# A change to a kernel

A Trainium2 kernel in raw Bass. Each change is traced through the code before it is run; then its result is given, and at the end why.

## The inputs

From the reference program:

~~~python
D_MODEL = 1024
BATCH = 1
SEQ = 256
DEPTH = 2
CHUNK = 64
N_MEM = 256
NORM_EPS = 1e-6
NEG_BIG = -1e30
GATE_CLIP = 60.0
MIX_WIDTH = D_MODEL
POOL_WIDTH = MIX_WIDTH // 2
POOL_WINDOWS = (2, 4, 8, 16)
POOL_GROUPS = len(POOL_WINDOWS)
POOL_GROUP_DIM = POOL_WIDTH // POOL_GROUPS
REC_WIDTH = MIX_WIDTH - POOL_WIDTH
REC_EXPAND = 128
REC_HEADS = REC_WIDTH // REC_EXPAND
REC_HEAD_DIM = REC_WIDTH // REC_HEADS
ATT_HEADS = 16
ATT_HEAD_DIM = MIX_WIDTH // ATT_HEADS
BAND_CHUNKS = 8
BAND = (BAND_CHUNKS + 1) * CHUNK
REL_CLIP = 256
MEM_HEADS = 4
MEM_HEAD_DIM = D_MODEL // MEM_HEADS
FF_DIM = 4 * D_MODEL
N_EVEN = (DEPTH + 1) // 2
N_ODD = DEPTH // 2
N_A_LAYERS = DEPTH // 2
N_B_LAYERS = DEPTH - N_A_LAYERS
HEAD_DIM = 64
SB_HEADS = D_MODEL // HEAD_DIM
SWA_Q_HEADS = D_MODEL // HEAD_DIM
SWA_KV_HEADS = 4
SWA_GROUP = SWA_Q_HEADS // SWA_KV_HEADS
WINDOW = 128
Q_BLOCK = 128
D_FF = 2816
ROPE_THETA = 10000.0
RMS_EPS = 1e-6
FFN_RES_SCALE = 0.5
def setup_inputs(seed=0):
    out = dict(first_inputs(seed))
    for name, value in second_inputs(seed + 1).items():
        if name != "x":
            out[name + "_2"] = value
    return out
def setup_inputs(seed=0):
    import zlib
    import numpy as np
    out = dict(_drawn_inputs(seed))
    spreads = {}
    factors = {'rec_out_gain': 2.774,
     'rel_bias': 4.163,
     'ffn1_norm_2': 8.0,
     'mix_norm_2': 8.0,
     'ffn2_norm_2': 8.0,
     'kv_norm_2': 8.0,
     'swa_sinks_2': 200.0,
     'final_norm_2': 23.749}
    for name, (base, spread) in spreads.items():
        noise = np.random.default_rng([zlib.crc32(name.encode()), seed]).standard_normal(out[name].shape)
        drawn = base * np.exp(spread * noise) if base else spread * noise
        out[name] = __import__('jax').numpy.asarray(drawn.astype(out[name].dtype))
    for name, factor in factors.items():
        out[name] = (out[name] * factor).astype(out[name].dtype)
    return out
~~~

## The kernel

This version passes the check below. Parts that the changes do not touch are left out, as marked.

~~~python
from contextlib import ExitStack
import numpy as np
import concourse.bass as bass
from concourse import mybir
P = 128
S = 256
TB = S // P
D = 1024
KT = D // P
CH = 256
RAW = 3
RING = 3
# ... lines 13 to 19 left out
LEVELS = (64, 32, 16, 8, 4, 2, 1)
# ... lines 21 to 36 left out
def constants():
# ... lines 38 to 43 left out
    for m in LEVELS:
# ... lines 45 to 65 left out
    for b in range(TB):
        qq = q[b][:, None]
        kk = tok[None, :]
        seen = slice(0, (b + 1) * P)
# ... lines 70 to 89 left out
def build(nc, a, out):
# ... lines 91 to 100 left out
    def sem(name):
        return ctx.enter_context(nc.semaphore(name))
    with ctx:
# ... lines 104 to 110 left out
        at_h, at_l, mem_h, mem_l = (t[:, :, i, :] for t in (at_hl, mem_hl) for i in range(2))
        hid_h = sb("hid_h", [P, 3, 2 * S], f32r)
        hid_l = sb("hid_l", [P, 3, 2 * S], f32r)
# ... lines 114 to 121 left out
        Y = ctx.enter_context(nc.psum_tensor("Y", [P, 4, 512], f32))
# ... lines 123 to 129 left out
        def tiles(ap, n):
            return ap.rearrange("p (a b) -> p a b", a=n)
        room(0, 0)
        u_t, f_t, v_t, g_t = (tiles(room(TB * 512), TB) for _ in range(4))
        q_d, k_d = (tiles(room(4 * S), 4) for _ in range(2))
        fall = [room(4 * S) for _ in range(2)]
# ... lines 136 to 138 left out
        span_c = room(len(LEVELS) * P)
        pair_c = room(len(LEVELS) * P)
        after_c = room(P)
        upto_c = room(P)
# ... lines 143 to 148 left out
        flat = "p a b -> p (a b)"
        pool_c = [both[0].rearrange(flat), fall[0]]
        pooled = both[1]
        mem_x = tiles(arena[:, 4 * TB * 512:4 * TB * 512 + TB * D], TB)
        exp_f = k_d.rearrange(flat)
        soft_f = fall[1]
# ... lines 155 to 189 left out
        up_used = sem("up_used")
        y_ready = sem("y_ready")
        squared = sem("squared")
        guessed = sem("guessed")
        x_ready = sem("x_ready")
        xn_ready = sem("xn_ready")
        xt_ready = sem("xt_ready")
        at_hi = sem("at_hi")
        at_lo = sem("at_lo")
        first_gain_in, first_ones_set, first_gain_ready = sem("first_gain_in"), sem("first_ones_set"), sem("first_gain_ready")
        half_in = [sem(f"half_in{i}") for i in range(HALVED)]
        half_hi, half_lo = sem("half_hi"), sem("half_lo")
        gains_in = [sem(f"gains_in{i}") for i in range(2)]
        gate_summed, up_summed = sem("gate_summed"), sem("up_summed")
        front_ready, front_turned, front_hi = sem("front_ready"), sem("front_turned"), sem("front_hi")
        hid_hi = sem("hid_hi")
        hid_lo = sem("hid_lo")
        act_seq = sem("act_seq")
        dve_seq = sem("dve_seq")
        tokens_in = [sem(f"tokens_in{b}") for b in range(TB)]
# ... lines 210 to 215 stand in the diff
        bias_in = [sem(f"bias_in{i}") for i in range(2)]
        lb_shifted, lb_exp = sem("lb_shifted"), sem("lb_exp")
        clipped, gates_exp, lb_scaled = sem("clipped"), sem("gates_exp"), sem("lb_scaled")
        gates_ln, keys_ready, decays_ready = sem("gates_ln"), sem("keys_ready"), sem("decays_ready")
        keys_shared, keys_exp = sem("keys_shared"), sem("keys_exp")
        keys_turned, keys_copied = sem("keys_turned"), sem("keys_copied")
        gated = sem("gated")
        pool_ready, pool_copied = sem("pool_ready"), sem("pool_copied")
        mix_ready, mix_hi, mix_lo = sem("mix_ready"), sem("mix_hi"), sem("mix_lo")
        level_sum, level_exp, level_both = sem("level_sum"), sem("level_exp"), sem("level_both")
        level_score, level_used = sem("level_score"), sem("level_used")
        rec_ready, rec_squared, rec_meaned = sem("rec_ready"), sem("rec_squared"), sem("rec_meaned")
        rec_guessed, rec_normed, rec_turned = sem("rec_guessed"), sem("rec_normed"), sem("rec_turned")
        rec_hi, rec_lo = sem("rec_hi"), sem("rec_lo")
        scores_ready = sem("scores_ready")
        scores_scaled = sem("scores_scaled")
        scores_max = sem("scores_max")
        probs_ready = sem("probs_ready")
        probs_scaled = sem("probs_scaled")
        probs_turned = sem("probs_turned")
# ... lines 236 to 256 left out
        def wide_col(name, l, c):
            part, first = c % 2 * 512, c // 2 * 512
            return weight(name, l)[part:part + 512, first:first + 512].rearrange("(k p) n -> p k n", p=P)
# ... lines 260 to 266 left out
        def by_parts(name):
            return [(name, 0, 4 * "qkv".index(part[0]) + int(part[1]), "N" if part[0] == "v" else "T", "at") for part in PARTS]
# ... lines 269 to 282 left out
        even_to = [wide(g_t, 0), wide(g_t, 1), None, f_t, None, u_t, halves(q_d, 0), halves(q_d, 1), None, v_t]
        qkv_to = [wide(vt, int(part[1])) if part[0] == "v" else halves(qT if part[0] == "q" else kT, int(part[1])) for part in PARTS]
# ... lines 285 to 341 left out
        before, so_far = [], dict(norm=0, rms=0, xn=0, turned=0, x=0, y=0, chunk=0, copied=0, hid=0,
                                  hid_hi=0, up=0, head=0, ctx=0, rot=0, front=0, summed=0)
        for s in net:
            before.append((s, Counts(**so_far)))
            for k, v in counts(s).items():
                so_far[k] += v
        N_CHUNKS = so_far["chunk"]
        REL_TURNS, GLU_TURNS = (N_REL - 2) // 3, (N_GLU - 2) // 2
        gain_done = []
        for s, at in before:
            if s[0] in ("post", "meanwhile"):
                gain_done.append((x_ready, at.x + TB))
            if s[0] in ("norm", "even_cols", "meanwhile"):
                gain_done.append((xn_ready, at.xn + TB))
        def behind_post(at):
            return Counts(at.norm + 1, at.rms + 1, at.xn, at.turned, at.x + 2, at.y, at.chunk, at.copied, at.hid,
                          at.hid_hi, at.up, at.head, at.ctx, at.rot, at.front, at.summed)
        SEEN_BLOCKS = ((0, P), (P, SEEN))
        def backwards(ap):
            return ap.rearrange("p (a b) -> p a b", b=P)[:, :, ::-1]
        def stick_bank(h):
            return C[:, h % 4, :]
        def halves_of(pair):
# ... lines 365 to 370 stand in the diff
        def part_bank(i):
            return Y[:, i % 2, :]
        def att_bank(p):
            return Y[:, 2 + p % 2, 0:S] if p < 5 else C[:, (p - 5) % 2, 0:S]
        def ctx_bank(kind, i):
            if kind == "mem":
                return Y[:, i, :] if i < 2 else C[:, i - 2, :]
        block = ctx.enter_context(nc.Block())
        @block.sync
        def _(sp):
            def load(src, slot, at, first=False):
                if not first:
                    sp.wait_ge(lo_split, at - RAW + 1)
                sp.dma_start(raw[:, slot, :].rearrange("p (k n) -> p k n", k=src.shape[1]), src) \
                    .then_inc(loaded[slot], 16)
            def load_halves(src, n):
                to = raw[:, n, :].rearrange("p (k n) -> p k n", k=KT)
                sp.dma_start(to[:, 0:4, :], src[:, 0:4, :]).then_inc(half_in[n], 16)
                sp.dma_start(to[:, 4:8, :], src[:, 4:8, :]).then_inc(loaded[n], 16)
            sp.dma_start(first_row, gain_rows[0][None, :]).then_inc(first_gain_in, 16)
# ... lines 391 to 441 left out
        def _(pool):
# ... lines 443 to 454 left out
            for s, at in before:
# ... lines 456 to 462 left out
                if s[0] == "even_cols":
# ... lines 464 to 468 left out
                    for to, src in ((og, a["rec_out_gain"][0].partition_broadcast(P)),
                                    (pool_w, a["pool_w"][0].rearrange("g c d -> c g d")),
                                    (pscale, a["pool_scale_by_group"]), (after_c, a["after"]), (upto_c, a["upto"]),
                                    (span_c, a["span"]), (pair_c, a["pair"])):
                        pool.dma_start(to, src).then_inc(even_in, 16)
# ... lines 474 to 482 left out
                elif s[0] == "att" and s[1] == "band":
# ... lines 484 to 486 left out
                    table = a["rel_reversed"]
                    def load_bias(p):
# ... lines 489 to 492 left out
                        for q, keys in ((0, S), (64, 192)):
                            src = bass.AP(table.tensor, first + q, [[1, 64], [2 * REL + 1, 2], [1, keys]])
# ... lines 495 to 514 left out
        def _(act):
# ... lines 516 to 522 left out
            def hi(n, t=None):
# ... lines 524 to 529 left out
                nc.scalar.activation(w_hi[:, n % RING, :], raw[:, n % RAW, :], ACT.Copy).then_inc(hi_split, 1)
            def hi_front(n):
                act.wait_ge(half_in[n], 16)
                nc.scalar.activation(w_hi[:, n, 0:1024], raw[:, n, 0:1024], ACT.Copy).then_inc(half_hi, 1)
            def hi_back(n):
                act.wait_ge(loaded[n], 16)
                nc.scalar.activation(w_hi[:, n, 1024:2048], raw[:, n, 1024:2048], ACT.Copy).then_inc(hi_split, 1)
            def guess(src, b, at, shift=0):
# ... lines 538 to 543 left out
                nc.scalar.activation(stat[:, 2, j:j + 1], stat[:, 1, j:j + 1], ACT.Exp, scale=-0.5).then_inc(guessed, 1)
# ... lines 545 to 555 left out
            def norm_hi(to, at, banks, blocks=range(TB)):
                for b in blocks:
                    for h in range(2):
                        act.wait_ge(xt_ready, at.turned + 2 * b + h + 1)
                        nc.scalar.activation((mem_h if to == "mem" else at_h)[:, 4 * h:4 * h + 4, b * P:(b + 1) * P],
                                             tiles(banks[:, 2 * b + h, :], 4), ACT.Copy).then_inc(at_hi, 1)
# ... lines 562 to 584 left out
            def norm(to, at, double, behind_rows):
                norm_guess(to, at, behind_rows)
                if double:
                    act.wait_ge(kdup_ready, 1)
                    nc.scalar.activation(kdup, C[:, 2:4, :].rearrange("p a (b c) -> p (a b) c", b=2), ACT.Copy) \
# ... lines 590 to 606 left out
            def copied(i, specs, to, at):
                if specs[i][3] == "W":
                    if to[i] is not None:
                        first = (i - 1) % 4
                        act.wait_ge(chunk_done, at.chunk + i + 1)
                        nc.scalar.activation(to[i], C[:, first:first + 2, :], ACT.Copy).then_inc(cols_copied, 2)
                    return
                act.wait_ge(chunk_done, at.chunk + i + 1)
                f = ACT.Silu if specs is even_cols and i < 2 else ACT.Copy
                src = Y[:, 2, :] if specs is even_cols and i == 0 else C[:, i % 4, :]
                nc.scalar.activation(to[i], tiles(src, 2), f).then_inc(cols_copied, 1)
            def part_copied(i, kind, at):
                act.wait_ge(chunk_done, at.chunk + i + 1)
                to, src, size = qkv_to[i], tiles(part_bank(i), 2), 64 ** -0.5 if PARTS[i][0] == "q" else 1.0
                if kind == "band" and PARTS[i][0] == "q":
                    to, src = backwards(to.rearrange(flat)), tiles(part_bank(i), 4)
                nc.scalar.activation(to, src, ACT.Copy, scale=size).then_inc(cols_copied, 1)
# ... lines 624 to 640 left out
            def kv_cols_(to, at):
                for i in range(2):
# ... lines 643 to 646 left out
                    nc.scalar.activation(to[i], tiles(Y[:, 3 * i, :], 2), ACT.Copy).then_inc(cols_copied, 1)
# ... lines 648 to 650 left out
            def front_out(at):
                act.wait_ge(front_turned, at.front + 1)
                return nc.scalar.activation(hid_h[:, 0, :], Y[:, 2, :], ACT.Copy)
            def relu_ff(at, same):
                n = at.chunk
                def units(j, t=None):
# ... lines 657 to 661 left out
                    nc.scalar.activation(hid_h[:, j % 3, :], relu[j % 3], ACT.Square).then_inc(hid_hi, 1)
# ... lines 663 to 671 left out
                def two(j, t=None):
# ... lines 673 to 675 left out
                with nc.scalar.Fori(0, REL_TURNS, 2) as t:
                    for j in range(1, 7):
                        two(j, t)
                for j in range(1 + 3 * REL_TURNS, N_REL - 1):
                    two(j)
# ... lines 681 to 704 left out
            def contexts(i, at, kind):
# ... lines 706 to 709 left out
                if kind == "mem":
                    nc.scalar.activation(at_h[:, 2 * i:2 * i + 2, :], tiles(ctx_bank(kind, i), 2), ACT.Copy).then_inc(ctx_hi, 1)
                elif kind == "band":
                    nc.scalar.activation(tiles(att_pair(0, i), 2), backwards(att_bank(i)), ACT.Copy).then_inc(ctx_hi, 1)
                else:
                    nc.scalar.activation(att_pair(0, i), att_bank(i), ACT.Copy).then_inc(ctx_hi, 1)
            def softmax(heads, at):
                h0 = at.head
                for i in range(heads + 4):
                    if i < heads:
# ... lines 720 to 722 left out
                        for b in range(TB):
                            j = 2 * i + b
                            last = nc.scalar.activation(pr[i % 3][:, b * S:(b + 1) * S], C[:, i % 2, b * S:(b + 1) * S], ACT.Exp,
                                                        bias=a_stat[:, 0, j:j + 1], scale=0.0625, accum_out=a_stat[:, 1, j:j + 1])
                        last.then_inc(probs_ready, 1)
                    if 2 <= i < heads + 2:
# ... lines 729 to 732 left out
                        nc.scalar.activation(pT[k % 2], C[:, 2 + k % 2, :], ACT.Copy).then_inc(probs_copied, 1)
                    if i >= 3 and i - 3 < heads:
                        contexts(i - 3, at, "mem")
            def exps(kind, p, at):
# ... lines 737 to 741 left out
                for h in (2 * p, 2 * p + 1):
                    for b, (first, end) in enumerate(SEEN_BLOCKS):
                        j = 2 * h + b
                        last = nc.scalar.activation(pair_pr[p % 3][:, h % 2, first:end], seen[h % 4][:, first:end], ACT.Exp,
                                                    bias=a_stat[:, 0, j:j + 1], accum_out=a_stat[:, 1, j:j + 1])
                    if kind == "swa" and h % 2 == 1:
                        last = nc.scalar.activation(a_stat[:, 3, 4 * p:4 * p + 4], a_stat[:, 3, 4 * p:4 * p + 4], ACT.Exp)
                    last.then_inc(probs_ready, 1)
            def swa(to, at):
                n = at.chunk
                def query(c):
                    act.wait_ge(chunk_done, n + c + 1)
                    nc.scalar.activation(to[c], tiles(part_bank(c), 2), ACT.Copy).then_inc(cols_copied, 1)
# ... lines 755 to 781 left out
            def softplus(p):
                for h in (2 * p, 2 * p + 1):
                    act.wait_ge(folded, h + 1)
                    nc.scalar.activation(band_sc[h % 4], band_sc[h % 4], ACT.Exp, scale=-1.0).then_inc(fold_exp, 1)
# ... lines 786 to 788 left out
            def weights(p):
                for h in (2 * p, 2 * p + 1):
# ... lines 791 to 793 left out
                    nc.scalar.activation(head_pT[h % 4], stick_bank(h)[:, 0:SEEN], ACT.Exp).then_inc(weights_ready, 1)
# ... lines 795 to 804 left out
                    if j - 1 in SCORES_BEHIND:
                        if kind == "band":
                            exps("band", SCORES_BEHIND[j - 1], at)
                        else:
                            softplus(SCORES_BEHIND[j - 1])
                    hi(at.chunk + j + AHEAD)
            def even_cols_(specs, to, at):
                f = f_t.rearrange(flat)
                for i in range(len(specs)):
                    hi(at.chunk + i + AHEAD)
                    copied(i, specs, to, at)
                    if i == 1:
                        exp_and_ln()
                        act.wait_ge(lb_shifted, 1)
                        nc.scalar.activation(not_lb, lb, ACT.Exp).then_inc(lb_exp, 1)
                        norm_guess("mem", at)
                    elif i == 4:
                        norm_hi("mem", at, Y)
                        act.wait_ge(clipped, 1)
                        again(nc.scalar.activation(soft_f, f, ACT.Abs))
                        again(nc.scalar.activation(soft_f, soft_f, ACT.Exp, scale=-1.0))
# ... lines 826 to 831 stand in the diff
                        act.wait_ge(pool_ready, 1)
                        nc.scalar.activation(pooled, Y[:, 2:4, :].rearrange("p a (b c) -> p (a b) c", b=2), ACT.Copy) \
                            .then_inc(pool_copied, 1)
                    elif i == 8:
                        act.wait_ge(lb_scaled, 1)
                        nc.scalar.activation(xn[:, 0, :], xn[:, 0, :], ACT.Ln, bias=1.0).then_inc(gates_ln, 1)
                        act.wait_ge(keys_turned, 1)
                        for b in range(TB):
                            last = nc.scalar.activation(k_d[:, :, b * P:(b + 1) * P], tiles(Y[:, b, :], 4), ACT.Copy)
                        last.then_inc(keys_copied, 1)
                        act.wait_ge(mix_ready, 1)
                        for g in range(4):
                            last = nc.scalar.activation(hid_pairs[0][:, g, :], Y[:, 2 + g // 2, g % 2 * S:(g % 2 + 1) * S], ACT.Copy,
# ... lines 845 to 856 stand in the diff
                last.then_inc(rec_squared, 1)
                act.wait_ge(rec_meaned, 1)
                again(nc.scalar.activation(h_stat[:, 1, :], h_stat[:, 0, :], ACT.Ln, bias=eps[:, 0:1], scale=1.0 / P))
                nc.scalar.activation(h_stat[:, 2, :], h_stat[:, 1, :], ACT.Exp, scale=-0.5).then_inc(rec_guessed, 1)
                hi(at.chunk + AHEAD)
                for b in range(TB):
                    act.wait_ge(rec_turned, b + 1)
                    nc.scalar.activation(at_h[:, 4:8, b * P:(b + 1) * P], tiles(C[:, b, :], 4), ACT.Copy).then_inc(rec_hi, 1)
                hi(at.chunk + 1 + AHEAD)
            act.wait_ge(setup, 1)
            exp_and_ln()
            for i, (s, at) in enumerate(before):
                behind = net[i - 2 if net[i - 1][0] == "add" else i - 1][0] in ("rows", "att", "swa", "relu_ff", "swiglu")
                if s == ("norm", "same") or s[0] == "post" and net[i + 1] == ("norm", "ahead"):
                    continue
                elif s == ("norm", "ahead") and net[i - 1][0] == "post":
                    post_ahead(before[i - 1][1], at)
                elif s == ("norm", "ahead"):
                    add_ahead(at)
                elif s[0] == "norm":
# ... lines 877 to 903 left out
        def _(dve):
# ... lines 905 to 910 left out
            def lo(n, t=None):
# ... lines 912 to 914 left out
                V.tensor_tensor(w_lo[:, n % RING, :], raw[:, n % RAW, :], w_hi[:, n % RING, :].bitcast(f32),
                                ALU.subtract).then_inc(lo_split, 1)
            def lo_front(n):
                dve.wait_ge(half_hi, n + 1)
                V.tensor_tensor(w_lo[:, n, 0:1024], raw[:, n, 0:1024], w_hi[:, n, 0:1024].bitcast(f32),
                                ALU.subtract).then_inc(half_lo, 1)
            def lo_back(n):
                dve.wait_ge(hi_split, n + 1)
                V.tensor_tensor(w_lo[:, n, 1024:2048], raw[:, n, 1024:2048], w_hi[:, n, 1024:2048].bitcast(f32),
                                ALU.subtract).then_inc(lo_split, 1)
# ... lines 925 to 929 left out
            def rms(b, at, shift):
                j = 2 * at.rms + b
                guess, v4, part, r = (stat[:, k, j:j + 1] for k in (2, 3, 4, 6))
                dve.wait_ge(guessed, j + 1 + shift)
                again(V.scalar_tensor_tensor(part, guess, v4, guess, ALU.mult, ALU.mult))
                again(V.scalar_tensor_tensor(r, part, 3.0, guess, ALU.add, ALU.mult))
            def scaled(src, b, at, same=False, shift=0):
# ... lines 937 to 941 left out
                if at.norm == 0:
                    dve.wait_ge(first_gain_ready, 1)
                    return V.scalar_tensor_tensor(xn[:, b, :], src, stat[:, 6, j:j + 1], Y[:, 0:2, :].rearrange(flat), ALU.mult, ALU.mult)
# ... lines 945 to 950 left out
            def norm_lo(to, at, banks, blocks=range(TB), some=range(2)):
                h, l = (mem_h, mem_l) if to == "mem" else (at_h, at_l)
                for b in blocks:
                    for k in some:
                        dve.wait_ge(at_hi, at.turned + 2 * b + k + 1)
                        part = (slice(None), slice(4 * k, 4 * k + 4), slice(b * P, (b + 1) * P))
                        V.tensor_tensor(l[part], tiles(banks[:, 2 * b + k, :], 4), h[part].bitcast(f32),
                                        ALU.subtract).then_inc(at_lo, 1)
# ... lines 959 to 974 left out
            def post_scale(b, at, shift=0):
                again(scaled(Y[:, 2 * b:2 * b + 2, :].rearrange(flat), b, at, shift=shift))
# ... lines 977 to 1011 left out
            def add(factor, at, blocks=range(TB)):
                for b in blocks:
# ... lines 1014 to 1017 left out
                    V.scalar_tensor_tensor(x[:, b, :], Y[:, 2 * b:2 * b + 2, :].rearrange(flat), factor, x[:, b, :],
# ... lines 1019 to 1022 left out
            def front_out(at, turned_hi, count):
                dve.wait_ge(turned_hi, count)
                V.tensor_tensor(hid_l[:, 0, :], Y[:, 2, :], hid_h[:, 0, :].bitcast(f32), ALU.subtract).then_inc(hid_lo, 1)
            def relu_ff(at):
                n = at.chunk
                def units(j, t=None):
# ... lines 1029 to 1031 left out
                    V.tensor_tensor(hid_l[:, j % 3, :], full[j % 3], hid_h[:, j % 3, :].bitcast(f32),
                                    ALU.subtract).then_inc(hid_lo, 1)
# ... lines 1034 to 1038 left out
                def two(j, t=None):
# ... lines 1040 to 1042 left out
                with nc.vector.Fori(0, REL_TURNS, 2) as t:
                    for j in range(1, 7):
                        two(j, t)
                for j in range(1 + 3 * REL_TURNS, N_REL - 1):
                    two(j)
            def swiglu(at):
                n = at.chunk
                def units(j, t=None):
# ... lines 1051 to 1057 left out
                    V.tensor_tensor(hid_h[:, j % 2, :], up, relu[j % 2], ALU.mult).then_inc(up_used, 1)
                    dve.wait_ge(up_used, step(2, at.up + j))
                    V.tensor_tensor(hid_l[:, j % 2, :], full[j % 2], hid_h[:, j % 2, :].bitcast(f32),
                                    ALU.subtract).then_inc(hid_lo, 1)
# ... lines 1062 to 1087 left out
            def contexts(i, at, kind):
                dve.wait_ge(ctx_hi, at.ctx + i + 1)
                if kind == "mem":
                    V.tensor_tensor(at_l[:, 2 * i:2 * i + 2, :], tiles(ctx_bank(kind, i), 2),
                                    at_h[:, 2 * i:2 * i + 2, :].bitcast(f32), ALU.subtract).then_inc(ctx_lo, 1)
                elif kind == "band":
                    V.tensor_tensor(tiles(att_pair(1, i), 2), backwards(att_bank(i)), tiles(att_pair(0, i).bitcast(f32), 2),
                                    ALU.subtract).then_inc(ctx_lo, 1)
                else:
                    V.tensor_tensor(att_pair(1, i), att_bank(i), att_pair(0, i).bitcast(f32), ALU.subtract).then_inc(ctx_lo, 1)
            def softmax(heads, at):
                h0 = at.head
                for i in range(heads + 5):
                    if i < heads:
                        two = slice(2 * i, 2 * i + 2)
# ... lines 1103 to 1105 left out
                        V.reduce_max(a_stat[:, 4, two], tiles(C[:, i % 2, :], 2), X).then_inc(scores_scaled, 1)
                        dve.wait_ge(scores_scaled, h0 + i + 1)
                        V.tensor_scalar(a_stat[:, 0, two], a_stat[:, 4, two], -0.0625, None, ALU.mult).then_inc(scores_max, 1)
                    if 1 <= i <= heads:
                        k = i - 1
                        two = slice(2 * k, 2 * k + 2)
                        dve.wait_ge(probs_ready, h0 + k + 1)
                        again(V.reciprocal(a_stat[:, 2, two], a_stat[:, 1, two]))
# ... lines 1114 to 1119 left out
            def maxima(kind, p, at, bank):
                h0 = at.head
                seen = band_sc if kind == "band" else swa_sc
                four = slice(4 * p, 4 * p + 4)
                if kind == "band":
                    dve.wait_ge(bias_in[p % 2], 32 * (p // 2 + 1))
                for h in (2 * p, 2 * p + 1):
# ... lines 1127 to 1129 left out
                    for b, (first, end) in enumerate(SEEN_BLOCKS):
# ... lines 1131 to 1134 left out
                        ins = V.tensor_tensor_reduce(
                            out=seen[h % 4][:, first:end], in0=bank(h)[:, first:end], in1=added, scale=size,
# ... lines 1137 to 1146 left out
            def shares(kind, p, at):
                four = slice(4 * p, 4 * p + 4)
# ... lines 1149 to 1158 left out
            def swa(at):
                n, bank = at.chunk, lambda h: C[:, h % 2, :]
# ... lines 1161 to 1164 left out
                maxima("swa", 0, at, bank)
                maxima("swa", 1, at, bank)
# ... lines 1167 to 1169 left out
                maxima("swa", 2, at, bank)
                lo(n + 4)
                probs_out(0, at)
                maxima("swa", 3, at, bank)
# ... lines 1174 to 1179 left out
                maxima("swa", 4, at, bank)
# ... lines 1181 to 1184 left out
                maxima("swa", 5, at, bank)
                contexts(2, at, "swa")
                probs_out(3, at)
                maxima("swa", 6, at, bank)
# ... lines 1189 to 1191 left out
                maxima("swa", 7, at, bank)
# ... lines 1193 to 1238 left out
            def rope_(t, c, done, bank=None):
                turned_to = Y[:, c if bank is None else bank, :]
# ... lines 1241 to 1256 left out
            def even_cols_(n, at):
                f = f_t.rearrange(flat)
                by_block = lambda t: t[:, None, :].broadcast_to([P, TB, 512])
                for i in range(n):
                    lo(at.chunk + i + AHEAD)
                    if i == 0:
                        dve.wait_ge(lb_in, 16)
                        V.tensor_tensor(lb, lb, lb, ALU.subtract).then_inc(lb_shifted, 1)
# ... lines 1265 to 1269 left out
                    elif i == 3:
# ... lines 1271 to 1273 left out
                        again(V.tensor_tensor(lb, not_lb, not_lb, ALU.subtract))
# ... lines 1275 to 1277 left out
                        norm_lo("mem", at, Y)
                    elif i == 5:
                        dve.wait_ge(even_in, 16 * 7)
                        by_head = g_t.rearrange("p b (h d) -> p (b h) d", h=4)
                        V.tensor_tensor(by_head, by_head, og[:, None, :].broadcast_to([P, 8, P]), ALU.mult).then_inc(gated, 1)
                    elif i == 6:
                        dve.wait_ge(gates_exp, 1)
                        again(V.scalar_tensor_tensor(soft_f, f, 0.0, soft_f, ALU.min, ALU.subtract))
                        V.tensor_tensor(key, soft_f, f, ALU.subtract).then_inc(keys_shared, 1)
                    elif i == 7:
                        V.tensor_tensor(tiles(xn[:, 0, :], 2), tiles(exp_f, 2), by_block(lb), ALU.mult).then_inc(lb_scaled, 1)
                        dve.wait_ge(keys_exp, 1)
                        V.tensor_tensor(tiles(key, 2), tiles(key, 2), by_block(not_lb), ALU.mult).then_inc(keys_ready, 1)
                    elif i == 8:
                        dve.wait_ge(gates_ln, 1)
                        dve.wait_ge(keys_shared, 1)
                        V.tensor_tensor(f, soft_f, xn[:, 0, :], ALU.add).then_inc(decays_ready, 1)
                        dve.wait_ge(mix_hi, 1)
                        for g in range(4):
                            last = V.scalar_tensor_tensor(hid_pairs[1][:, g, :], Y[:, 2 + g // 2, g % 2 * S:(g % 2 + 1) * S],
                                                          pscale[:, g:g + 1], hid_pairs[0][:, g, :].bitcast(f32),
# ... lines 1299 to 1304 stand in the diff
                        if l >= 2:
                            dve.wait_ge(level_score, l)
                        m = P if l == 0 else LEVELS[l - 1]
                        by_half = lambda t, k: t.rearrange(flat).rearrange("p (j two m) -> p j two m", two=2, m=m)[:, :, k, :]
                        decay = tiles(fall[l % 2], 4)
                        V.tensor_tensor(by_half(both[l % 2], 0), by_half(k_d, 0), by_half(decay, 0), ALU.mult)
                        V.tensor_tensor(by_half(both[l % 2], 1), by_half(q_d, 1), by_half(decay, 1), ALU.mult).then_inc(level_both, 1)
                    if l == 0:
                        dve.wait_ge(level_score, 1)
                        dve.wait_ge(ident_in, 16)
                        for b in range(TB):
                            last = V.tensor_tensor(score[b], tiles(C[:, b, :], 4), ident[:, None, :].broadcast_to([P, 4, P]), ALU.mult)
                        last.then_inc(level_used, 1)
                    if l >= 1:
                        dve.wait_ge(level_score, l + 1)
                        bank = 2 * (l % 2)
                        if l == 1:
                            V.tensor_copy(score[2], tiles(C[:, bank, :], 4)).then_inc(level_used, 1)
                        else:
                            pairs = pair_c[:, (l - 2) * P:(l - 1) * P].bitcast(i32)[:, None, :].broadcast_to([P, 4, P])
                            dve.wait_ge(level_used, l)
                            for b in range(TB):
                                last = V.copy_predicated(score[b], pairs, tiles(C[:, bank + b, :], 4))
# ... lines 1328 to 1340 left out
                for b in range(TB):
                    dve.wait_ge(rec_hi, b + 1)
                    part = (slice(None), slice(4, 8), slice(b * P, (b + 1) * P))
                    V.tensor_tensor(at_l[part], tiles(C[:, b, :], 4), at_h[part].bitcast(f32), ALU.subtract).then_inc(rec_lo, 1)
# ... lines 1345 to 1385 left out
        def _(pe):
            mm = nc.tensor.matmul
            def split_ready(n, t=None):
                pe.wait_ge(lo_split, n + 1 if t is None else t * 6 + (n + 1))
            def front_part(n, h, l, b, to, split, passes=(0, 2, 1)):
                wh, wl = (w[:, n % RING, :].rearrange("p (k c) -> p k c", k=KT) for w in (w_hi, w_lo))
                part = slice(b * P, (b + 1) * P)
                for j in passes:
# ... lines 1394 to 1397 left out
                    for k in range(KT):
# ... lines 1399 to 1401 left out
                        last = mm(to[:, b * S:(b + 1) * S], still[:, k, part], moving[:, k, :],
                                  start=j == 0 and k == 0, stop=j == (2 if len(passes) == 3 and passes[2] == 2 else 1) and k == KT - 1)
                return last
            def front_one(n, to, at, banks, whole=False):
                front_part(n, at_h, at_l, 0, to, at.turned - 4, range(3) if whole else (0, 2))
# ... lines 1407 to 1409 left out
                if not whole:
                    front_part(n, at_h, at_l, 0, to, at.turned - 4, (1,))
                front_part(n, at_h, at_l, 1, to, at.turned - 4).then_inc(chunk_done, 1)
# ... lines 1413 to 1419 left out
            def pair_chunk(n, hl, pair, t=None, some=range(2)):
                split_ready(n, t)
                wh, wl = (w[:, n % RING, :].rearrange("p (k c) -> p k c", k=KT) for w in (w_hi, w_lo))
                for i in some:
                    part = slice(i * P, (i + 1) * P)
                    to = C[:, 2 * pair + i, :]
                    for k in range(KT):
                        mm(tiles(to, 2), wh[:, k, part], hl[:, k, :, :], start=k == 0, stop=False)
                        last = mm(to[:, S:2 * S], wl[:, k, part], hl[:, k, 0, :], start=False, stop=k == KT - 1)
                if 1 in some:
                    last.then_inc(chunk_done, 1)
            def col_chunk(n, kind, h, l, bank, t=None, split=None, some=range(2)):
# ... lines 1432 to 1435 left out
                for i in some:
                    part = slice(i * P, (i + 1) * P)
                    to = bank[:, i * S:(i + 1) * S]
                    if kind == "T":
                        passes = [((wh[:, k, part], h[:, k, :]), (wh[:, k, part], l[:, k, :]), (wl[:, k, part], h[:, k, :]))
                                  for k in range(KT)]
                    else:
                        passes = [((h[:, k, part], wh[:, k, :]), (h[:, k, part], wl[:, k, :]), (l[:, k, part], wh[:, k, :]))
# ... lines 1444 to 1447 left out
                    for step, (k, j) in enumerate(order):
                        if split is not None and step % 4 == 0 and (kind == "N" or i == 0) and step // KT != 1:
                            pe.wait_ge(at_hi if step < KT else at_lo, split + (2 * i if kind == "N" else 2) + k // 4 + 1)
                        last = mm(to, *passes[k][j], start=step == 0, stop=step == 3 * KT - 1)
                if 1 in some:
                    last.then_inc(chunk_done, 1)
            def wide_chunk(n, h, l, banks, part):
                split_ready(n)
                wh, wl = (w[:, n % RING, :].rearrange("p (k c) -> p k c", k=4) for w in (w_hi, w_lo))
                for b in range(TB):
                    for k in range(4):
                        tokens = (slice(None), 4 * part + k, slice(b * P, (b + 1) * P))
                        for still, moving, j in ((h, wh, 0), (h, wl, 1), (l, wh, 2)):
                            last = mm(banks[:, b, :], still[tokens], moving[:, k, :],
                                      start=part == 0 and k == 0 and j == 0, stop=part == 1 and k == 3 and j == 2)
                last.then_inc(chunk_done, 1)
            def col_halves(n, bank, at=None):
                wh, wl = (w[:, n, :].rearrange("p (k c) -> p k c", k=KT) for w in (w_hi, w_lo))
                for i in range(2):
                    part = slice(i * P, (i + 1) * P)
                    for step, (half, j) in enumerate(((0, 0), (1, 0), (0, 2), (0, 1), (1, 2), (1, 1))):
# ... lines 1469 to 1474 left out
                        for k in range(4 * half, 4 * half + 4):
                            still, moving = ((at_h, wh), (at_h, wl), (at_l, wh))[j]
                            last = mm(bank[:, i * S:(i + 1) * S], still[:, k, part], moving[:, k, :],
                                      start=step == 0 and k == 0, stop=step == 5 and k == KT - 1)
                last.then_inc(chunk_done, 1)
            def row_chunk(n, h, l, first, end, t=None, blocks=range(TB), parts=range(2)):
                split_ready(n, t)
                wh, wl = (w[:, n % RING, :].rearrange("p (k c) -> p k c", k=2) for w in (w_hi, w_lo))
                for b in blocks:
                    for k in parts:
                        part = slice(b * P, (b + 1) * P)
                        for still, moving, j in ((h[k], wh, 0), (h[k], wl, 1), (l[k], wh, 2)):
                            for half in range(2):
                                last = mm(Y[:, 2 * b + half, :], still[:, part], moving[:, k, half * 512:(half + 1) * 512],
# ... lines 1489 to 1493 left out
            def cols(specs, at, some=None):
                for i in range(len(specs)) if some is None else some:
                    kind, src = specs[i][3:]
                    h, l = (mem_h, mem_l) if src == "mem" else (at_h, at_l)
# ... lines 1498 to 1515 left out
            def rows(at, some, of=None):
                def chunk(r, blocks=range(TB)):
                    h, l = hid_pairs if of is None and r < 2 else (at_h, at_l)
# ... lines 1519 to 1543 left out
            def stay_warm(n):
                for _ in range(n):
                    mm(C[:, 3, :], zeros[:, 0:P], zeros[:], start=True, stop=True)
            def hidden(slot):
                return [[t[:, slot, k * S:(k + 1) * S] for k in range(2)] for t in (hid_h, hid_l)]
# ... lines 1549 to 1576 left out
            def swiglu(at, same):
                n = at.chunk
                h, l = (mem_h, mem_l) if same else (at_h, at_l)
# ... lines 1580 to 1624 left out
            def softmax(heads, at):
                h0 = at.head
                pe.wait_ge(cols_copied, at.copied)
                for i in range(heads + 3):
                    if i < heads:
                        if i >= 2:
                            pe.wait_ge(probs_ready, h0 + i - 1)
                        for b in range(TB):
                            for k in range(2):
                                last = mm(C[:, i % 2, b * S:(b + 1) * S], qT[:, 2 * i + k, b * P:(b + 1) * P],
# ... lines 1635 to 1644 left out
                    if i >= 3:
                        k = i - 3
                        pe.wait_ge(probs_copied, h0 + k + 1)
                        for half in range(2):
                            for kb in range(2):
                                first = k * S + half * P
                                last = mm(ctx_bank("mem", k)[:, half * S:(half + 1) * S], vt[:, kb, first:first + P],
# ... lines 1652 to 1654 left out
            def scores(kind, p, at, bank):
                for b, (first, end) in enumerate(SEEN_BLOCKS):
                    for h in (2 * p, 2 * p + 1):
                        keys = half_of(kT, h) if kind == "band" else kdup[64 * (h % 2):64 * (h % 2) + 64, h // 4, :]
                        last = mm(bank(h)[:, first:end], half_of(qT, h)[:, b * P:(b + 1) * P], keys[:, 0:end - first],
# ... lines 1660 to 1671 left out
            def context(p, to, value, used):
                for kb in range(2):
                    for h in (2 * p, 2 * p + 1):
                        last = mm(to[64 * (h % 2):64 * (h % 2) + 64, kb * P:S], vt[:, kb, value(h) * 64:value(h) * 64 + 64],
# ... lines 1676 to 1678 left out
            def swa(at):
                n = at.chunk
                def query(c, half):
                    if c >= 2 and half == 0:
                        pe.wait_ge(rotated, at.rot + c - 1)
                    col_chunk(n + c, "T", at_h, at_l, part_bank(c), split=at.turned - 4 if c == 0 else None, some=[half])
# ... lines 1685 to 1752 left out
            def stick_scores(p):
                if p >= 2:
                    pe.wait_ge(weights_ready, 2 * p - 2)
                for kb in range(2):
                    for h in (2 * p, 2 * p + 1):
                        last = mm(stick_bank(h)[:, kb * S:S + kb * P], half_of(kT, h)[:, kb * P:(kb + 1) * P],
# ... lines 1759 to 1761 left out
            def suffixes(p):
                for h in (2 * p, 2 * p + 1):
# ... lines 1764 to 1767 left out
                    mm(to[:, 0:SEEN], suffix_c, keep, start=False, stop=False, skip_group_check=True)
                    mm(to[:, P:S], minus_c, keep[:, S:SEEN], start=False, stop=False, skip_group_check=True)
                    mm(tiles(to[:, 0:SEEN], 3)[:, 0:3:2, :], ident_b[:], unseen_b[:, None, :].broadcast_to([P, 2, P]),
                       start=False, stop=True, skip_group_check=True).then_inc(suffix_ready, 1)
            def att(kind, specs, at):
# ... lines 1773 to 1777 left out
                for j in range(14):
                    if j < 12:
# ... lines 1780 to 1783 left out
                        else:
                            col_chunk(n + j, specs[j][3], at_h, at_l, part_bank(j), split=at.turned - 4 if j == 0 else None)
# ... lines 1786 to 1815 left out
            def rope_(t, c, bank):
                mm(Y[:, bank, :], turn_c, halves(t, c), start=True, stop=True).then_inc(turned, 1)
# ... lines 1818 to 1821 left out
            def kv_cols_(at):
                n = at.chunk
                front_one(n, Y[:, 0, :], at, C)
                col_chunk(n + 1, "T", at_h, at_l, Y[:, 3, :], some=[0])
                norm(at, C)
                col_chunk(n + 1, "T", at_h, at_l, Y[:, 3, :], some=[1])
            def double(at):
                pe.wait_ge(rotated, at.rot)
                for h in range(4):
                    last = mm(C[:, 2 + h // 2, h % 2 * S:(h % 2 + 1) * S], low_c if h % 2 == 0 else high_c, kT[:, h // 2, :],
                              start=True, stop=True)
                last.then_inc(kdup_ready, 1)
            def even_cols_(specs, at):
                for i in range(len(specs)):
# ... lines 1836 to 1839 left out
                    elif i == 6:
                        pe.wait_ge(at_lo, at.turned + 4)
                        pe.wait_ge(pool_in, 32)
                        pe.wait_ge(cols_copied, at.copied + 6)
                        for g in range(4):
                            for b in range(TB):
                                table = pool_c[g // 2][:, (g % 2 * 2 + b) * S:(g % 2 * 2 + b + 1) * S]
                                last = mm(Y[:, 2 + g // 2, g % 2 * S:(g % 2 + 1) * S], u_t[:, b, g * P:(g + 1) * P], table,
                                          start=b == 0, stop=b == 1)
                        last.then_inc(pool_ready, 1)
                    elif i == 8:
                        pe.wait_ge(keys_ready, 1)
                        for b in range(TB):
                            for h in range(4):
                                last = nc.tensor.transpose(Y[:, b, h * P:(h + 1) * P], tiles(key, 8)[:, 4 * b + h, :], ident[:])
                        last.then_inc(keys_turned, 1)
                        pe.wait_ge(pool_copied, 1)
                        pe.wait_ge(even_in, 16 * 7)
                        for g in range(4):
                            last = mm(Y[:, 2 + g // 2, g % 2 * S:(g % 2 + 1) * S], pool_w[:, g, :], pooled[:, g, :],
                                      start=True, stop=True)
                        last.then_inc(mix_ready, 1)
# ... lines 1862 to 1878 stand in the diff
                        pe.wait_ge(cols_copied, at.copied)
                        for b in range(TB):
                            part = slice(b * P, (b + 1) * P)
                            for h in range(4):
                                last = mm(C[:, b, h * P:(h + 1) * P], k_d[:, h, part], q_d[:, h, part], start=True, stop=True)
                        last.then_inc(level_score, 1)
                    if l >= 1:
                        pe.wait_ge(level_both, l)
                        if l >= 2:
                            pe.wait_ge(level_used, l - 1)
                        qk = both[(l - 1) % 2]
                        bank = 2 * (l % 2)
                        for b in range(1 if l == 1 else TB):
                            for h in range(4):
                                keys = qk[:, h, 0:P] if l == 1 else qk[:, h, b * P:(b + 1) * P]
                                queries = qk[:, h, P:S] if l == 1 else keys
                                last = mm(C[:, bank + b, h * P:(h + 1) * P], keys, queries, start=True, stop=True)
                        last.then_inc(level_score, 1)
                pe.wait_ge(level_used, 2 + len(LEVELS))
                pe.wait_ge(level_exp, 1 + len(LEVELS))
                for b in range(TB):
                    for h in range(4):
                        head = slice(h * P, (h + 1) * P)
                        if b == 1:
                            mm(C[:, 2 + b, head], score[2][:, h, :], v_t[:, 0, head], start=True, stop=False)
                        last = mm(C[:, 2 + b, head], score[b][:, h, :], v_t[:, b, head], start=b == 0, stop=True)
# ... lines 1905 to 1913 left out
            for (s, at), last, after in zip(before, [None] + net, net[1:] + [None]):
                if s[0] == "norm" and s[1] not in ("out", "same"):
                    if last is None:
                        pe.wait_ge(first_ones_set, 1)
                        pe.wait_ge(first_gain_in, 16)
                        for k in range(2):
                            gained = mm(Y[:, k, :], first_ones, first_row[:, k * 512:(k + 1) * 512], start=True, stop=True)
# ... lines 1921 to 1961 left out
    data = {k: np.ascontiguousarray(v) for k, v in inputs.items() if k not in ("rel_bias", "pool_scale")}
# ... lines 1963 to 1972 left out
~~~

## The check

Each version is built for the chip and then run in the instruction-level simulator with its race detector on. The run must end, and the outputs must be finite and agree with the reference within bounds. A version can fail by a data race, a semaphore race, a deadlock, NaN or inf, wrong values, a read of memory that it has not written, or a refusal by the build. The simulator fills memory that was never written with NaN and refuses most reads of bytes that still belong to an earlier tile. The race detector takes semaphore waits and drains, with what follows from them, as order. Queue order serves between TensorE's matmuls and transposes, except in the row-tile case below; on another engine it does not order a compute instruction's write after an earlier compute instruction's read, whatever the distance. It also counts as data races, when nothing orders them, two engines on one PSUM bank and 32-partition quadrant, reads included; two matmuls from different row tiles of one tiling mode into one bank and quadrant; and two Pool instructions in which different Q7 cores both read or both write the same 16 partitions, the cores being counted from each operand's start partition. A wait on an engine's compute instruction covers its earlier compute instructions. Most reads of SBUF or PSUM bytes last written under another tensor's name are refused, padding included.

## Change 1, to the kernel above

~~~diff
--- before.py
+++ after.py
@@ -210,6 +210,7 @@
         mem_in, ident_in = sem("mem_in"), sem("ident_in")
         setup = sem("setup")
         out_done = sem("out_done")
+        span_rounded, decays_hi, decays_lo = sem("span_rounded"), sem("decays_hi"), sem("decays_lo")
         lb_in, even_in, pool_in = sem("lb_in"), sem("even_in"), sem("pool_in")
         stick_in, swa_in = sem("stick_in"), sem("swa_in")
         bias_masked, shares_ready = sem("bias_masked"), sem("shares_ready")
@@ -365,6 +366,7 @@
             return C[:, 2 * pair:2 * pair + 2, :].rearrange("p i (a n) -> p i n a", a=2)
         def front_bank(same):
             return C[:, 3, :] if same else Y[:, 0, :]
+        f_h, f_l = (t[:, 0:4, :] for t in (at_h, at_l))
         hid_pairs = [t.rearrange("p a (b c) -> p (a b) c", c=S) for t in (hid_h, hid_l)]
         def att_pair(k, i):
             return hid_pairs[k][:, i, :] if i < 6 else (at_h, at_l)[k][:, i, :]
@@ -826,6 +828,10 @@
                     elif i == 5:
                         nc.scalar.activation(soft_f, soft_f, ACT.Ln, bias=1.0)
                         nc.scalar.activation(exp_f, f, ACT.Exp, scale=-1.0).then_inc(gates_exp, 1)
+                    elif i == 6:
+                        act.wait_ge(even_in, 16 * 7)
+                        nc.scalar.activation(hid_h[:, 2, :], span_c[:, 0:4 * P], ACT.Copy)
+                        nc.scalar.activation(hid_l[:, 2, 0:2 * P], span_c[:, 4 * P:6 * P], ACT.Copy).then_inc(span_rounded, 1)
                     elif i == 7:
                         act.wait_ge(keys_shared, 1)
                         nc.scalar.activation(key, key, ACT.Exp).then_inc(keys_exp, 1)
@@ -845,12 +851,18 @@
                                                         scale=pscale[:, g:g + 1])
                         last.then_inc(mix_hi, 1)
             def even(at):
+                act.wait_ge(decays_ready, 1)
+                nc.scalar.activation(f_h, tiles(f_t.rearrange(flat), 4), ACT.Copy).then_inc(decays_hi, 1)
                 for l in range(1 + len(LEVELS)):
                     act.wait_ge(level_sum, l + 1)
                     if l >= 2:
                         act.wait_ge(level_both, l - 1)
                     bank = 2 * (l % 2)
-                    nc.scalar.activation(tiles(fall[l % 2], 2), Y[:, bank:bank + 2, :], ACT.Exp).then_inc(level_exp, 1)
+                    to, sums = tiles(fall[l % 2], 2), Y[:, bank:bank + 2, :]
+                    if 1 <= l <= 6:
+                        to = fall[l % 2].rearrange("p (h b t) -> p h b t", h=4, b=TB)
+                        sums = Y[:, :, :].rearrange("p h (b two t) -> p h b two t", b=TB, two=2)[:, :, :, (l - 1) % 2, :]
+                    nc.scalar.activation(to, sums, ACT.Exp).then_inc(level_exp, 1)
                 act.wait_ge(rec_ready, 1)
                 for b in range(TB):
                     last = nc.scalar.activation(xn[:, b, 512:1024], C[:, 2 + b, :], ACT.Square)
@@ -1299,6 +1311,8 @@
                                                           ALU.mult, ALU.subtract)
                         last.then_inc(mix_lo, 1)
             def even(at):
+                dve.wait_ge(decays_hi, 1)
+                V.tensor_tensor(f_l, tiles(f_t.rearrange(flat), 4), f_h.bitcast(f32), ALU.subtract).then_inc(decays_lo, 1)
                 for l in range(2 + len(LEVELS)):
                     if l < 1 + len(LEVELS):
                         dve.wait_ge(level_exp, l + 1)
@@ -1862,17 +1876,32 @@
             def even(at):
                 pe.wait_ge(decays_ready, 1)
                 pe.wait_ge(keys_copied, 1)
+                def two_sums(l):
+                    pe.wait_ge(level_exp, l)
+                    for h in range(4):
+                        for b in range(TB):
+                            part = (slice(None), 2 * b + h // 2, slice(h % 2 * P, (h % 2 + 1) * P))
+                            to = Y[:, h, b * S:(b + 1) * S]
+                            tables = (hid_h, hid_l)[l // 5][:, 2, l // 2 % 2 * S:l // 2 % 2 * S + S]
+                            mm(to, f_h[part], tables, start=True, stop=False)
+                            last = mm(to, f_l[part], tables, start=False, stop=True)
+                    last.then_inc(level_sum, 2)
                 for l in range(2 + len(LEVELS)):
-                    if l < 1 + len(LEVELS):
-                        if l == 1:
-                            pe.wait_ge(mix_lo, 1)
-                        if l >= 2:
-                            pe.wait_ge(level_exp, l - 1)
+                    if l == 1:
+                        pe.wait_ge(mix_lo, 1)
+                        pe.wait_ge(span_rounded, 1)
+                        pe.wait_ge(decays_lo, 1)
+                    if l in (1, 2, 4):
+                        two_sums((1, 3, 5)[l // 2])
+                    if l in (0, 6):
+                        lev = 0 if l == 0 else 7
+                        if lev == 7:
+                            pe.wait_ge(level_exp, 7)
                         for h in range(4):
                             for b in range(TB):
-                                table = (after_c, upto_c)[b] if l == 0 else span_c[:, (l - 1) * P:l * P]
+                                table = (after_c, upto_c)[b] if lev == 0 else span_c[:, (lev - 1) * P:lev * P]
                                 to = h % 2 * S + b * P
-                                last = mm(Y[:, 2 * (l % 2) + h // 2, to:to + P], f_t[:, b, h * P:(h + 1) * P], table,
+                                last = mm(Y[:, 2 * (lev % 2) + h // 2, to:to + P], f_t[:, b, h * P:(h + 1) * P], table,
                                           start=True, stop=True)
                         last.then_inc(level_sum, 1)
                     if l == 0:
~~~

### Trace

1. Hunks, in order.
   - Three semaphores are added: `span_rounded`, `decays_hi`, `decays_lo`.
   - `f_h, f_l` name tiles 0:4 of `at_h`/`at_l`, giving [P, 4, 256].
   - ACT in `even_cols_`, i == 6: waits `even_in` 112, copies span columns 0:512 to `hid_h` slot 2 and 512:768 to `hid_l` slot 2.
   - ACT in `even`: writes `f_h`; the exp for l = 1..6 reads Y across four banks.
   - DVE in `even`: writes `f_l`.
   - PE in `even`: `two_sums` fills Y banks 0-3 for two levels at a time (`level_sum` +2); levels 0 and 7 keep the old form, and level 7 moves to l == 6.

2. Span rounding. Seven DMAs each do `pool.dma_start(to, src).then_inc(even_in, 16)`, so 112 means that all have landed, `span_c` among them. ACT reads only after that wait.
   - Could the earlier wait stall? DVE already takes the same wait at i == 5, and ACT has finished `copied(6)` by then. The Pool's own waits before the DMAs (lines 464 to 468) are left out.
   - Both copies write f32r tensors from an fp32 source. The increment sits on the second, and a wait on it covers the first.

3. Is `hid` slot 2 in use? `hid_pairs` folds three slots into six pairs of 256 columns. The mix writes `hid_pairs[0][:, g, :]` for g = 0..3, which is slots 0 and 1. Slot 2 is pairs 4 and 5, and `rows` takes `hid_pairs` only for r < 2, which is four pairs of rows. Later writers, such as `att_pair` with i = 4, 5, come after PE's table reads, which reach ACT through `level_sum`. No overlap appears in the printed lines.

4. Is `at_h[:, 0:4]` still read by PE's column chunks when ACT writes `f_h`? `even_to` has ten entries, the last `v_t`. ACT at i = 9 runs `act.wait_ge(chunk_done, at.chunk + i + 1)`, thus +10, before it reaches `even`. All ten chunks have ended, and with them the reads of both `at_h` and `at_l`.
   - DVE writes `f_l` after `decays_hi`, so the same order passes on to it.
   - DVE's earlier `norm_lo` reads of `at_h` precede `at_lo`, which PE awaited before its chunks finished.
   - Later, `rec_hi` and `rec_lo` write tiles 4:8 only. These bytes are free.

5. Data order for the split. ACT waits `decays_ready` 1, posted by DVE's final write of `f`. DVE then reads `f_t` and `f_h` behind `decays_hi` 1, which also orders its read after its own write of `f`. PE waits `decays_lo` 1 and `span_rounded` 1 at l == 1, before `two_sums(1)`. Every first read has its writer.

6. Layout. `f_t` flat index is b*512 + h*128 + d. In [4, 256] this is tile 2b + h//2, column h%2*128, exactly `part`. For b = 1, h = 3 it is tile 3, columns 128:256, flat 896 = 512 + 384. Correct.
   - Tables: l = 1 gives `hid_h` columns 0:256 (levels 1, 2). l = 3 gives 1//1 selection `l // 2 % 2` = 1, columns 256:512 (levels 3, 4). l = 5 gives `5 // 5` = 1, so `hid_l`, with `5 // 2 % 2` = 0, columns 0:256 (levels 5, 6). Level 7 uses `span_c[:, 768:896]`.
   - The output Y[:, h, b*256:...] holds [two, t]. ACT takes index (l - 1) % 2: level 1 → 0, level 2 → 1, level 6 → 1. The target `"p (h b t)"` equals the old h*256 + b*128 order.

7. Step 6's phrase "1//1 selection" is a slip: for l = 3 the tensor index is 3 // 5 = 0, so `hid_h`; the columns stand.

8. Accumulation bits. In bank h, the b = 0 group (start, stop) is complete before b = 1 issues start=True. The PSUM page of the Trainium skill says that `first_mm` clears bits over the whole bank and not data, so the finished half keeps its sums and the b = 1 second matmul adds to its own columns. Output is 256 fp32, within a bank.

9. Semaphore values. l = 0: `level_sum` 1. l = 1: `two_sums(1)` waits `level_exp` 1 and leaves 3. l = 2: `(1, 3, 5)[1]` = 3, waits `level_exp` 3, leaves 5. l = 4: waits 5, leaves 7. l = 6: waits 7, leaves 8. ACT needs l + 1 for l = 0..7: ends at 8. Only PE raises this semaphore.

10. Does a wait close a cycle?
    - `level_exp` 3 needs ACT l = 2, with `level_both` 1, from DVE l = 0, which needs only `level_exp` 1.
    - `level_exp` 5 needs ACT l = 4, `level_sum` 5 and `level_both` 3. DVE l = 2 needs `level_exp` 3 and `level_score` 2, posted at PE l = 1. DVE's l = 1 second half needs `level_score` 2 also.
    - `level_exp` 7 needs ACT l = 6, `level_sum` 7 and `level_both` 5. DVE l = 4 needs `level_score` 4, posted at PE l = 3, and in its l = 3 second half `level_score` 4.
    - PE l = 8 needs `level_both` 8: DVE l = 7, `level_exp` 8, `level_score` 7 from PE l = 6. Each is posted earlier on its queue.

11. PSUM conflicts. Level 0 writes banks 0, 1 after `keys_copied`; ACT or DVE may still read the mix in banks 2, 3. `two_sums(1)` touches all four, but `mix_lo` 1 follows `mix_hi`, so both readers are done, and `level_exp` 1 frees banks 0, 1. `two_sums(3)` and `(5)` wait for both exps of the pair before. Level 7 in banks 2, 3 waits `level_exp` 7; ACT then reads `Y[:, 2:4, :]`, since 1 <= 7 <= 6 is false. No two engines meet.

12. Lost waits: the former per-level `level_exp, l - 1` guarded Y only. `fall` reuse keeps `level_both, l - 1`; `both` keeps `level_score`; C keeps `level_used`. `pooled` = `both[1]`: DVE l = 1 waits `level_exp` 2, behind PE's sums, which follow the mix matmuls.

13. Operands. ACT reads a PSUM pattern of partition plus [4, 2, 128], across four banks. The advanced-details page of the Trainium skill says that one instruction may read several banks. The matmuls pair f32r with f32r, both written as f32r. Precision: `f` goes as high plus residue. The tables would be exact if they hold small integers; lines 45 to 65 that fill them are left out, though their name and use as sums fit.

14. Weighing. No fault found. The riskiest new access is the write of `f_h` over `at_h`, closed by `act.wait_ge(chunk_done, at.chunk + i + 1)` at i = 9; next is the four-bank write, closed by `pe.wait_ge(level_exp, l)` with `mix_lo`. What remains open is the unseen table contents and the total of semaphores. The forecast is that the check passes.

Verdict before the run: it passes the check (chance of passing: 87 in 100).

### Result

The version passed the check. It also gave the right result on a Trainium2 chip.

## Why change 1 passed

A near version read memory that it had not written, or went out of bounds:

~~~text
RuntimeError: Attempt to read data for sbuf tensor hid_l (id: 14) accessed memory that's uninitialized
~~~

From that version to this one:

~~~diff
--- before.py
+++ after.py
@@ -1883,5 +1883,5 @@
                             part = (slice(None), 2 * b + h // 2, slice(h % 2 * P, (h % 2 + 1) * P))
                             to = Y[:, h, b * S:(b + 1) * S]
-                            tables = (hid_h, hid_l)[l // 5][:, 2, l // 3 % 2 * S:l // 3 % 2 * S + S]
+                            tables = (hid_h, hid_l)[l // 5][:, 2, l // 2 % 2 * S:l // 2 % 2 * S + S]
                             mm(to, f_h[part], tables, start=True, stop=False)
                             last = mm(to, f_l[part], tables, start=False, stop=True)
~~~

The easiest place to break is the table lookup in `two_sums`. ACT rounds six levels of `span_c` into two tensors: `hid_h[:, 2, :]` takes columns 0:512 (levels 1 to 4), while `hid_l[:, 2, 0:2 * P]` takes 512:768 (levels 5 and 6), filling only 256 of that slot's 512 columns. `(hid_h, hid_l)[l // 5][:, 2, l // 2 % 2 * S:l // 2 % 2 * S + S]` must land inside those parts. For l = 1, 3, 5 it gives `hid_h` 0:256, `hid_h` 256:512 and `hid_l` 0:256, each written before `span_rounded`, which PE awaits at l == 1.

The near version's `l // 3 % 2` gives 0, 1, 1. It agrees for l = 1 and 3, but for l = 5 it picks `hid_l` columns 256:512, which this code does not write. The message names `hid_l` as uninitialized, which fits that one differing trip. The deciding rule, that unwritten bytes may as a rule not be read, comes from the check's text and the message.

The other new accesses are ordered too: `f_h` after the `chunk_done` wait at the tenth chunk, `f_l` behind `decays_hi`, and the four Y banks behind `level_exp`, with `mix_lo` before the first pair.

The trace in hindsight. The forecast was right. Step 6 decided it: with l = 5 it obtained `hid_l` and "columns 0:256 (levels 5, 6)", exactly the part that step 1 records as filled from 512:768. The slip "1//1 selection" in step 6 is put right by step 7, since 3 // 5 = 0. Recounted, `level_sum` runs 1, 3, 5, 7, 8 and the waits in step 10 close. Step 13 rested on left-out lines for the tables being exact under rounding; the matching outputs settle that the precision is enough. Step 14's doubt over the semaphore total is settled by the build. Step 14 ranked the `at_h` reuse as riskiest, while the near version failed at the table index.

To carry over. When tables are packed unevenly into slots of two reused tensors, evaluate the index expression for every loop value and compare each resulting column range with the range that the packing copy wrote, the half-filled slot above all.
